# A change to a kernel

A Trainium2 kernel in Tile. Each change is traced through the code before it is run; then its result is given, and at the end why.

## The inputs

From the reference program:

~~~python
D_MODEL = 1024
BATCH = 1
SEQ = 512
DEPTH = 1
DEC_BATCH = 8
DEC_SEQ = 4
PAST_LEN = 1024
PAGE_SIZE = 128
EPS = 1e-6
GLA_HEADS = 4
GLA_DK = D_MODEL // 2 // GLA_HEADS
GLA_DV = D_MODEL // GLA_HEADS
GLA_RANK = 16
GLA_TAU = 16.0
GLA_CHUNK = 64
GLA_SCALE = GLA_DK ** -0.5
DSW_GROUPS = ((128, 1), (512, 4), (2048, 16))
DSW_N_GROUPS = len(DSW_GROUPS)
DSW_HEADS = 4
DSW_HEAD_DIM = 64
DSW_SCALE = DSW_HEAD_DIM ** -0.5
BAND_BLOCK = 128
ROPE_THETA = 10000.0
D_FF = -(-8 * D_MODEL // (3 * 256)) * 256
GLA_QK_W = GLA_HEADS * GLA_DK
GLA_V_W = GLA_HEADS * GLA_DV
DSW_W = DSW_N_GROUPS * DSW_HEADS * DSW_HEAD_DIM
DSW_OUT_W = DSW_HEADS * DSW_HEAD_DIM
IN_SIZES = (GLA_QK_W, GLA_QK_W, GLA_V_W, GLA_V_W, GLA_RANK, DSW_W, DSW_W, DSW_W, D_MODEL, D_MODEL)
IN_W = sum(IN_SIZES)
IN_OFFSETS = tuple(int(o) for o in np.cumsum(IN_SIZES)[:-1])
kernel_name = "gla_dilated_window_hybrid_adaln_step"
_drawn_inputs = setup_inputs
def setup_inputs(seed: int = 0) -> dict:
    key = jax.random.key(seed)
    ks = jax.random.split(key, 24)
    nrm = lambda k, shape, scale: jax.random.normal(k, shape, jnp.float32) * scale
    D = D_MODEL
    kv_shape = lambda win: (DEPTH, DEC_BATCH, min(win, PAST_LEN), 2, DSW_HEADS, DSW_HEAD_DIM)
    return {
        "x_prompt": nrm(ks[0], (BATCH, SEQ, D), 1.0),
        "x_sample": nrm(ks[1], (DEC_BATCH, DEC_SEQ, D), 1.0),
        "state_gla": nrm(ks[2], (DEPTH, DEC_BATCH, GLA_HEADS, GLA_DK, GLA_DV), 1.0),
        "cache_kv_w128": nrm(ks[3], kv_shape(DSW_GROUPS[0][0]), 1.0),
        "cache_kv_w512": nrm(ks[4], kv_shape(DSW_GROUPS[1][0]), 1.0),
        "cache_kv_w2048": nrm(ks[5], kv_shape(DSW_GROUPS[2][0]), 1.0),
        "c_prompt": nrm(ks[6], (BATCH, D), 1.0),
        "c_sample": nrm(ks[7], (DEC_BATCH, D), 1.0),
        "norm1_g": 1.0 + nrm(ks[8], (DEPTH, D), 0.05),
        "norm2_g": 1.0 + nrm(ks[9], (DEPTH, D), 0.05),
        "w_ada": nrm(ks[10], (DEPTH, D, 6 * D), 0.5 * D ** -0.5),
        "b_ada": nrm(ks[11], (DEPTH, 6 * D), 0.02),
        "w_in": nrm(ks[12], (DEPTH, D, IN_W), D ** -0.5),
        "b_in": nrm(ks[13], (DEPTH, IN_W), 0.02),
        "w_alpha2": nrm(ks[14], (DEPTH, GLA_RANK, GLA_QK_W), GLA_RANK ** -0.5),
        "b_alpha2": nrm(ks[15], (DEPTH, GLA_QK_W), 0.1),
        "gla_norm_g": 1.0 + nrm(ks[16], (DEPTH, GLA_DV), 0.05),
        "w_proj_a": nrm(ks[17], (DEPTH, GLA_V_W, D), GLA_V_W ** -0.5),
        "w_proj_b": nrm(ks[18], (DEPTH, DSW_OUT_W, D), DSW_OUT_W ** -0.5),
        "w_out": nrm(ks[19], (DEPTH, D, D), D ** -0.5),
        "w_up": nrm(ks[20], (DEPTH, D, 2 * D_FF), D ** -0.5),
        "w_down": nrm(ks[21], (DEPTH, D_FF, D), D_FF ** -0.5),
        "normf_g": 1.0 + nrm(ks[22], (D,), 0.05),
    }
def setup_inputs(seed=0):
    import zlib
    import numpy as np
    out = dict(_drawn_inputs(seed))
    spreads = {}
    factors = {'norm2_g': 4.054, 'gla_norm_g': 8.0}
    for name, (base, spread) in spreads.items():
        noise = np.random.default_rng([zlib.crc32(name.encode()), seed]).standard_normal(out[name].shape)
        drawn = base * np.exp(spread * noise) if base else spread * noise
        out[name] = __import__('jax').numpy.asarray(drawn.astype(out[name].dtype))
    for name, factor in factors.items():
        out[name] = (out[name] * factor).astype(out[name].dtype)
    return out
~~~

## The kernel

This version passes the check below. Parts that the changes do not touch are left out, as marked.

~~~python
from contextlib import ExitStack
import numpy as np
import concourse.bass as bass
from concourse import mybir
F32 = mybir.dt.float32
F32R = mybir.dt.float32r
AF = mybir.ActivationFunctionType
ALU = mybir.AluOpType
AX = mybir.AxisListType
PSUM = bass.MemoryType.PSUM
D = 1024
NP = 512
NB = 8
NS = 4
T = NP + NB * NS
NH = T // 2
KD = D // 128
DFF = 2816
KF = DFF // 128
PAST = 1024
EPS = 1e-6
OFF = dict(gq=0, gk=512, gv=1024, gr=2048, glr=3072, dq=3088, dk=3856, dv=4624, ga=5392, gb=6416)
NEG = -1.0e30
FT = {}
# ... lines 25 to 27 left out
NFT = len(FT)
CA = {}
# ... lines 30 to 35 left out
NA = _o
CB = ["cos", "sin", "wal4", "glrw", "bvs", "glam", "m12", "pm0", "pm1", "bvg0", "bvg1", "bvd0", "bvd1"]
NRAW = 2112
GB_ORDER = [("gb", m) for m in range(6)] + [("pb", 0), ("pb", 1), ("gb", 6), ("pb", 2), ("pb", 3), ("gb", 7)]
GB_ORDER += [("pb", m) for m in range(4, 8)]
def up_order():
    seq = []
    for m in range(KF):
        seq += [("u1", m), ("u2", m)]
    return seq
def _tables():
    f = np.float32
    half = 32
    inv = (10000.0 ** (-(np.arange(half, dtype=f) / f(half)).astype(np.float64))).astype(f)
    pos = np.concatenate([np.arange(NP, dtype=f), np.tile(PAST + np.arange(NS, dtype=f), NB)])
    ang = (pos[:, None] * inv[None, :]).astype(f).astype(np.float64)
    c, s = np.cos(ang).astype(f).T, np.sin(ang).astype(f).T
    cos = np.concatenate([c, c, c, c], 0)
    sin = np.concatenate([-s, s, -s, s], 0)
    return cos, sin
def prep(inp):
    f = np.float32
    inp = {k: np.asarray(v) for k, v in inp.items()}
    W = inp["w_in"][0]
    A = {}
    x = np.concatenate([inp["x_prompt"][0], inp["x_sample"].reshape(NB * NS, D)], 0)
    A["xT"] = np.ascontiguousarray(x.T.reshape(KD, 128, T))
    def slab(w):
        k, n = w.shape
        return w.reshape(k // 128, 128, n).transpose(1, 0, 2).reshape(128, -1)
    def ft(n, i):
        return W[:, OFF[n] + 128 * i: OFF[n] + 128 * (i + 1)]
# ... lines 68 to 101 left out
    def adap(c0, c1):
        pcs.append(slab(np.concatenate([wa[:, c0:c0 + 128], wa[:, c1:c1 + 128]], 1)))
# ... lines 104 to 113 left out
    def put(n, v):
        a, b = CA[n]
        ca[:v.shape[0], a:b] = v.reshape(v.shape[0], -1)
# ... lines 117 to 151 left out
    put("gms", np.tile(gms, (4, 1)))
# ... lines 153 to 170 left out
    def putb(n, v, c0=0):
        i = CB.index(n)
        cb[i, :v.shape[0], c0:c0 + v.shape[1]] = v
# ... lines 174 to 208 left out
    def kT(cache):
        k = cache[0][:, :, 0]
        r = k.shape[1]
        return k.reshape(NB, r, 2, 2, 64).transpose(3, 4, 0, 2, 1).reshape(128, NB, 2, r)
    def vv(cache):
        return cache[0][:, :, 1].reshape(NB, -1, 256)
# ... lines 215 to 228 left out
    A["rest"] = np.ascontiguousarray(c2[0].reshape(NB, 64, 16, 512)[:, :, 4:])
    return A
OUTS = {
    "y": (KD, 128, T), "sp": (4, 128, 256),
    "kp0": (2, 128, 128), "kp1": (2, 128, 512), "kp2": (2, 128, 512),
    "vp0": (128, 256), "vp1": (128, 4, 256), "vp2": (128, 4, 256),
    "ss": (4, 128, 2048),
    "kn0": (128, NB * 2, 128), "kn1": (4, 128, 16, 128), "kn2": (2, 128, 2080),
    "vn0": (4, 124, 512), "vn1": (4, 127, 2048), "vn2": (4, 64, 2048), "vnew": (96, 256),
    "rest": (NB, 64, 12, 512),
}
def finish(o):
    y = o["y"].reshape(D, T).T
    yp = np.ascontiguousarray(y[:NP]).reshape(1, NP, D)
    ys = np.ascontiguousarray(y[NP:]).reshape(NB, NS, D)
    sp = o["sp"].reshape(1, 1, 4, 128, 256)
    def kp(a):
        n = a.shape[2]
        return a.reshape(4, 64, n).transpose(2, 0, 1)
    def vp(a):
        return a.reshape(NP, 4, 64)
    kvp = [np.stack([kp(o["kp%d" % g]), vp(o["vp%d" % g]) if g else o["vp0"].reshape(128, 4, 64)], 1)[None, None]
           for g in range(3)]
    ss = o["ss"].transpose(1, 0, 2).reshape(128, NB, 4, 256).transpose(1, 2, 0, 3)[None]
    vnew = o["vnew"].reshape(3, NB, NS, 4, 64)
    def kb(a):
        r = a.shape[-1]
        return a.reshape(2, 64, NB, 2, r).transpose(2, 4, 3, 0, 1).reshape(NB, r, 4, 64)
    kn0 = kb(o["kn0"].reshape(128, NB, 2, 128))
    vn0 = o["vn0"].reshape(4, 124, 2, 256).transpose(0, 2, 1, 3).reshape(NB, 124, 4, 64)
    kv0 = np.stack([kn0, np.concatenate([vn0, vnew[0]], 1)], 2)[None]
    k1 = o["kn1"].transpose(1, 0, 2, 3).reshape(128, NB, 2, 4, 128).transpose(0, 1, 2, 4, 3).reshape(128, NB, 2, 512)
    v1 = o["vn1"].reshape(4, 127, 2, 4, 256).transpose(0, 2, 1, 3, 4).reshape(NB, 508, 4, 64)
    kv1 = np.stack([kb(k1), np.concatenate([v1, vnew[1]], 1)], 2)[None]
    k2 = o["kn2"].transpose(1, 0, 2).reshape(128, NB, 2, 4, 65)
    k2 = kb(np.ascontiguousarray(k2.transpose(0, 1, 2, 4, 3)).reshape(128, NB, 2, 260)).reshape(NB, 65, 4, 4, 64)
    v2 = o["vn2"].reshape(4, 64, 2, 4, 256).transpose(0, 2, 1, 3, 4).reshape(NB, 64, 4, 4, 64)
    rest = o["rest"].reshape(NB, 64, 12, 2, 4, 64)
    used = np.stack([k2[:, :64], v2], 3)
    old = np.concatenate([used, rest], 2).reshape(NB, 1024, 2, 4, 64)
    new = np.stack([k2[:, 64], vnew[2]], 2)
    kv2 = np.concatenate([old, new], 1)[None]
    return (yp, ys, sp, kvp[0], kvp[1], kvp[2], ss, kv0, kv1, kv2)
class Body:
    def __init__(self, tc, I, O):
        self.tc, self.nc, self.I, self.O = tc, tc.nc, I, O
        self.lanes = [[], [], []]
        self.late = []
        self.nid = 0
    def t2(self, name="t", dt=F32, pool=None):
        self.nid += 1
        return (pool or self.heap).tile([128, T], dt, tag="t2", name="%s_%d" % (name, self.nid))
    def kv(self, name="kv"):
        self.nid += 1
        return self.kvp.tile([128, NRAW], F32, tag="kv", name="%s_%d" % (name, self.nid))
    def mm(self):
        self.nid += 1
        return self.pmm.tile([128, 2, 512], F32, tag="mm", name="mm_%d" % self.nid)
    def sd(self):
        self.nid += 1
        return self.psd.tile([128, 512], F32, tag="sd", name="sd_%d" % self.nid)
    def c(self, n):
        a, b = CA[n]
        return self.ca[:, a:b]
    def bias(self, n, i):
        j = CA["bft"][0] + FT[(n, i)]
        return self.ca[:, j:j + 1]
    def nbias(self, n, i):
        j = FT[(n, i)]
        return self.nb[:, j:j + 1]
    def cbt(self, n, w=T):
        t = self.t2(n)
        self.nc.sync.dma_start(t[:, :w], self.I["cb"][CB.index(n)][:, :w])
        return t
    def tick(self, n=1):
        for _ in range(n):
            self.pump()
    def pump(self, lanes=None):
        for l in lanes or range(len(self.lanes)):
            q = self.lanes[l]
            while q:
                try:
                    next(q[0])
                    break
                except StopIteration:
                    q.pop(0)
        late, self.late = self.late, []
        for n, fn in late:
            if n <= 0:
                fn()
            else:
                self.late.append((n - 1, fn))
    def drain(self, l):
        while self.lanes[l]:
            self.pump((l,))
    def later(self, fn, n=1):
        self.late.append((n, fn))
    def store(self, dst, src, n=1):
        self.later(lambda: self.nc.sync.dma_start(dst, src), n)
    def act_set(self, i):
        nc = self.nc
        nc.scalar.add_instruction(mybir.InstLoadActFuncSet(name=nc.get_next_instruction_name(), act_func_set_id=i,
                                                           ins=[], outs=[]))
    def w_init(self):
        self.raw = {}
        self.chunks = {}
        self.npiece = 0
        self.nchunk = 0
        self.pos = 0
        self.total = self.I["wst"].shape[0]
    def w_dma(self, upto):
        while self.npiece < min(upto, self.total):
            self.nid += 1
            t = self.rawp.tile([128, 2048], F32, tag="raw", name="raw_%d" % self.npiece)
            self.nc.sync.dma_start(t, self.I["wst"][self.npiece])
            self.raw[self.npiece] = t
            self.npiece += 1
    def w_split(self, upto):
        while self.nchunk <= min(upto, 2 * self.total - 1):
            c = self.nchunk
            p = c // 2
            self.w_dma(p + 1)
            src = self.raw[p][:, (c % 2) * 1024:(c % 2 + 1) * 1024]
            hi = self.hip.tile([128, 1024], F32R, tag="hi", name="hi_%d" % c)
            lo = self.hip.tile([128, 1024], F32R, tag="lo", name="lo_%d" % c)
            self.nc.scalar.copy(hi, src)
            self.nc.vector.tensor_sub(lo, src, hi)
            self.chunks[c] = (hi, lo)
            self.chunks.pop(c - 4, None)
            self.nchunk += 1
            if c % 2 == 1:
                self.raw.pop(p - 3, None)
                self.w_dma(p + 3)
    def w_heap(self, n):
        assert self.pos % 8 == 0
        assert self.nchunk * 8 <= self.pos + 8
        out = []
        b = self.pos
        self.pos += n
        while b < self.pos:
            w = min(4, self.pos - b)
            c, o = divmod(b, 8)
            if c in self.chunks:
# ... lines 372 to 380 left out
            if b % 16 == 0:
                self.w_dma(b // 16 + 2)
        self.nchunk = max(self.nchunk, -(-self.pos // 8))
        return out
    def w_get(self, n):
        b = self.pos
        self.pos += n
        c, o = divmod(b, 8)
        assert (b + n - 1) // 8 == c
        self.w_split(c + 1)
        hi, lo = self.chunks[c]
        return hi[:, o * 128:(o + n) * 128], lo[:, o * 128:(o + n) * 128]
    @staticmethod
    def halves(ps):
        return [ps[:, 0, :NH], ps[:, 1, :NH]]
    def mm_k(self, outs, w, x, first, last):
        wh, wl = w
        xh, xl = x
        nc = self.nc
        for h in range(2):
            nc.tensor.matmul(outs[h], lhsT=wh, rhs=xh[:, h * NH:(h + 1) * NH], start=first, stop=False)
        for h in range(2):
            nc.tensor.matmul(outs[h], lhsT=wh, rhs=xl[:, h * NH:(h + 1) * NH], start=False, stop=False)
        for h in range(2):
            nc.tensor.matmul(outs[h], lhsT=wl, rhs=xh[:, h * NH:(h + 1) * NH], start=False, stop=last)
    def fm_tile(self, X, ws=None):
        ps = self.mm()
        outs = self.halves(ps)
        n = len(X)
        for k in range(n):
            self.mm_k(outs, ws[k] if ws else self.w_get(1), X[k], k == 0, k == n - 1)
        return ps
    @staticmethod
    def two(t):
        return t[:, :].rearrange("p (h n) -> p h n", h=2)
    def split(self, src, name, pool=None):
        hi = self.t2(name + "h", F32R, pool)
        lo = self.t2(name + "l", F32R, pool)
        self.nc.scalar.copy(hi, src)
        self.nc.vector.tensor_sub(lo, src, hi)
        return hi, lo
    def ada_load(self, p):
        t = self.kv("ada")
        self.nc.sync.dma_start(t[:, :2048], self.I["wada"][p])
        return t
    def ada_mm(self, w, psum):
        nc = self.nc
        pa = psum()
        c = self.csil
        for k in range(KD):
            j = k % 4
            nc.tensor.matmul(pa[32 * j:32 * j + 32, :256], lhsT=c[:, 32 * k:32 * k + 32],
                             rhs=w[:, 256 * k:256 * k + 256], start=(k < 4), stop=(k >= 4))
        sb = self.sm.tile([128, 256], F32, tag="adasb", name="adasb_%d" % self.bump(), bufs=2)
        nc.scalar.copy(sb, pa[:, :256])
        return sb, pa
    def ada_sum(self, t):
        sb, pa = t
        nc = self.nc
        sel = self.c("sel")
        nc.tensor.matmul(pa[:, 256:265], lhsT=sb[:, 0:128], rhs=sel, start=True, stop=True)
        nc.tensor.matmul(pa[:, 272:281], lhsT=sb[:, 128:256], rhs=sel, start=True, stop=True)
        return pa[:, 256:288]
    def ada_shift_scale(self, po, A, B, ng, ish, isc, t):
        nc = self.nc
        ba, b1 = self.c("bada"), self.b1
        nc.vector.tensor_scalar(B[:, t, :], po[:, 0:9], ba[:, 8 * ish + t:8 * ish + t + 1], None, op0=ALU.add)
        nc.vector.tensor_scalar(A[:, t, :], po[:, 16:25], b1[:, 8 * isc + t:8 * isc + t + 1], ng[:, t:t + 1],
                                op0=ALU.add, op1=ALU.mult)
    def ada_gate(self, po, G, ig, t):
        nc = self.nc
        ba = self.c("bada")
        for e in range(2):
            i = 8 * ig + t + e
            nc.vector.tensor_scalar(G[:, t + e, :], po[:, 16 * e:16 * e + 9], ba[:, i:i + 1], None, op0=ALU.add)
# ... lines 456 to 475 left out
    def bc(self, v):
        return v.unsqueeze(2).to_broadcast([128, 8, 4])
    def modulate(self, dst, src, A, B, t, c0=0, c1=T):
        nc = self.nc
        e = min(c1, NP)
        nc.scalar.activation(dst[:, c0:e], src[:, c0:e], AF.Identity, bias=B[:, t, 0:1], scale=A[:, t, 0:1])
        if c1 == T:
            s3 = src[:, NP:T].rearrange("p (b s) -> p b s", s=4)
            d3 = dst[:, NP:T].rearrange("p (b s) -> p b s", s=4)
            nc.vector.tensor_mul(d3, s3, self.bc(A[:, t, 1:9]))
            nc.vector.tensor_add(d3, d3, self.bc(B[:, t, 1:9]))
    def rstd(self, psh, scale, eps):
        nc = self.nc
        r = self.t2("rstd")
        for h in range(2):
            nc.scalar.activation(r[:, h * NH:(h + 1) * NH], psh[h], AF.Ln, bias=eps, scale=scale)
        nc.scalar.activation(r, r, AF.Exp, scale=-0.5)
        return r
    def run(self):
        nc, tc, I, O = self.nc, self.tc, self.I, self.O
        with ExitStack() as es:
            P = lambda **k: es.enter_context(tc.tile_pool(**k))
# ... lines 498 to 503 left out
            with ExitStack() as em:
                Q = lambda **k: em.enter_context(tc.tile_pool(**k))
# ... lines 506 to 514 left out
    def startup(self):
        nc, I = self.nc, self.I
        self.w_init()
        self.ca = self.cp.tile([128, NA], F32, name="ca")
# ... lines 519 to 523 left out
        def load(k):
            if k % 5 < 2:
                ada[k] = self.kv("ada")
            else:
                ada[k] = self.rawp.tile([128, 2048], F32, tag="raw", name="ada_%d" % self.bump())
            nc.sync.dma_start(ada[k][:, :2048], I["wada"][k])
            ws[k] = self.t2("ws")
            nc.sync.dma_start(ws[k][:, :384], I["ws"][k])
        for k in range(5):
            load(k)
        self.ones = self.cp.tile([128, 128], F32, name="ones")
        nc.vector.memset(self.ones, 1.0)
        self.eps = self.cp.tile([128, 2], F32, name="eps")
        nc.vector.memset(self.eps[:, 0:1], EPS)
        nc.vector.memset(self.eps[:, 1:2], EPS * 128.0)
        self.b1 = self.cp.tile([128, 48], F32, name="b1")
        nc.vector.tensor_scalar_add(self.b1, self.c("bada"), 1.0)
        self.csil = self.cp.tile([128, 256], F32, name="csil")
# ... lines 542 to 547 left out
        mk = lambda n: self.cp.tile([128, 8, 9], F32, name=n)
        self.A2, self.B2, self.G1, self.G2 = mk("A2"), mk("B2"), mk("G1"), mk("G2")
        A, B = mk("A1"), mk("B1")
        self.hs = self.cp.tile([128, KD, 32], F32, name="hs")
        self.dec = self.cp.tile([128, 4, 8], F32, name="dec")
        self.fac = self.cp.tile([128, 4, 3, 8], F32, name="fac")
        nc.gpsimd.memset(self.fac, 1.0)
        self.h = []
        with self.tc.tile_pool(name="pstart", bufs=1, space=PSUM) as pp:
            acc = lambda: pp.tile([128, 2, 512], F32, tag="acc", bufs=3, name="acc_%d" % self.bump())
            s1 = lambda: pp.tile([128, 512], F32, tag="s1", bufs=2, name="s1_%d" % self.bump())
# ... lines 559 to 561 left out
            def warm(n):
                for _ in range(n):
                    nc.tensor.matmul(pw[:, 0, :128], lhsT=self.ones, rhs=self.ones, start=True, stop=True)
            warm(34)
            sq = [self.t2("sq") for _ in range(KD)]
# ... lines 567 to 572 left out
            for h in range(2):
                nc.tensor.matmul(ps[:, h, :NH], lhsT=self.ones, rhs=ss[:, h * NH:(h + 1) * NH], start=True, stop=True)
            r = self.rstd(self.halves(ps), 1.0 / D, self.eps[:, 0:1])
            wsp = {}
            def early(k):
                (nc.gpsimd if k % 3 == 2 else nc.vector).tensor_mul(x[k], x[k], r)
                wk = ws.pop(k)
                wh, wl = self.t2("wsh", F32R), self.t2("wsl", F32R)
                nc.scalar.copy(wh[:, :384], wk[:, :384])
                nc.gpsimd.tensor_sub(wl[:, :384], wk[:, :384], wh[:, :384])
                wsp[k] = (wh, wl)
            def prep(k, t):
                self.ada_shift_scale(self.ada_sum(t), A, B, self.c("n1g"), 0, 1, k)
                self.modulate(x[k], x[k], A, B, k)
                self.h.append(self.split(x[k], "h"))
                nc.gpsimd.tensor_copy(self.hs[:, k, :], x[k][:, NP:T])
# ... lines 589 to 596 left out
            for k in range(KD):
# ... lines 598 to 608 left out
                for m in range(3):
                    self.mm_k(self.halves(accs[m]), (wh[:, 128 * m:128 * m + 128], wl[:, 128 * m:128 * m + 128]),
                              self.h[k], k == 0, k == KD - 1)
                    if m == 1:
                        t = self.ada_mm(ada.pop(k + 2), s1) if k + 2 < KD else None
            self.w_split(0)
            p2 = [s1(), s1()]
            w = self.gw[0]
# ... lines 617 to 622 left out
            for m in range(3):
                self.kd[m] = self.evac_bias(accs[m], "gk", m)
            self.w_split(1)
            self.lr = self.t2("lr")
            for h in range(2):
                nc.scalar.activation(self.lr[:, h * NH:(h + 1) * NH], p2[h][:, :NH], AF.Identity, bias=self.c("glrb"))
    def bump(self):
        self.nid += 1
        return self.nid
    def evac_bias(self, ps, n, i):
        t = self.t2(n)
        self.nc.scalar.activation(self.two(t), ps[:, :, :NH], AF.Identity, bias=self.bias(n, i))
        return t
    def gates(self):
# ... lines 637 to 645 left out
        for hd in range(4):
            b2 = self.c("ba2")[:, hd:hd + 1]
            ab, mn = self.t2("ab"), self.t2("mn")
            for h in range(2):
                z = self.sd()
                nc.tensor.matmul(z[:, :NH], lhsT=wal[:, 128 * hd:128 * hd + 128], rhs=lr[:, h * NH:(h + 1) * NH],
                                 start=True, stop=True)
                sl = slice(h * NH, (h + 1) * NH)
                nc.scalar.activation(ab[:, sl], z[:, :NH], AF.Abs, bias=b2)
# ... lines 655 to 684 left out
    def gla_head(self, hd):
# ... lines 686 to 695 left out
        for j in range(4):
            s = 128 * j
            nc.tensor.matmul(pa[:, s:s + 64], lhsT=kd[:, s:s + 128], rhs=qg[:, s:s + 64], start=True, stop=True)
            nc.tensor.matmul(pa[:, s + 64:s + 128], lhsT=km[:, s:s + 128], rhs=qg[:, s + 64:s + 128], start=True, stop=True)
        att = self.t2("att")
        nc.vector.tensor_mul(att[:, :NP].rearrange("p (j c) -> p j c", j=4), pa[:, :].rearrange("p (j c) -> p j c", j=4),
                             self.glam[:, 0:128].unsqueeze(1).to_broadcast([128, 4, 128]))
        pq = self.sd()
        nc.tensor.matmul(pq[r, :128], lhsT=kl[:, NP:T], rhs=ident, start=True, stop=True)
        nc.tensor.matmul(pq[r, 128:160], lhsT=kd[:, NP:T], rhs=qg[:, NP:T], start=True, stop=True)
        nc.scalar.copy(self.kls[r, :], pq[r, :128])
        nc.vector.tensor_mul(self.ats[r, :], pq[r, 128:160], self.c("gms")[r, :])
# ... lines 708 to 712 left out
        S = {}
# ... lines 714 to 716 left out
        for j in range(4):
            nc.tensor.matmul(us[j // 2][:, o(j)], lhsT=klt[:, 128 * j:128 * j + 128], rhs=v(j), start=True, stop=True)
        for j in range(4):
            u, t = us[j // 2][:, o(j)], st[j // 2][:, o(j)]
# ... lines 721 to 728 left out
        for half in range(2):
            ps = self.sd()
            hs = slice(128 * half, 128 * half + 128)
            for j in range(4):
                c = slice(128 * j, 128 * j + 128)
                nc.tensor.matmul(ps[:, c], lhsT=v(j)[:, hs], rhs=att[:, c], start=True, stop=(j == 0))
                if j:
                    nc.tensor.matmul(ps[:, c], lhsT=S[j][:, hs], rhs=qp[:, c], start=False, stop=True)
            self.o[2 * hd + half] = self.t2("o")
            nc.scalar.copy(self.o[2 * hd + half][:, :NP], ps)
        self.qg[hd] = None
        yield
    def s0_load(self, i):
        t = self.kv("s0")
        self.nc.sync.dma_start(t[:, :2048], self.I["s0"][i])
        return t
    def gla_sample(self):
# ... lines 746 to 750 left out
        for i in range(4):
            cur = nxt
            nxt = self.s0_load(i + 1) if i < 3 else None
            for bb in range(2):
                b = 2 * i + bb
                for hd in range(4):
                    nc.tensor.matmul(acc[32 * hd:32 * hd + 32, :256], lhsT=self.qgbd[:, hd, b, :],
                                     rhs=cur[:, (bb * 4 + hd) * 256:(bb * 4 + hd + 1) * 256], start=(b == 0), stop=False)
            yield
        for hd in range(4):
            r = slice(32 * hd, 32 * hd + 32)
            nc.tensor.matmul(acc[r, :256], lhsT=self.ats[r, :], rhs=self.vs[r, :], start=False, stop=True)
        ot = self.sm.tile([128, 256], F32, tag="osT", name="osT", bufs=1)
        nc.scalar.copy(ot, acc[:, :256])
# ... lines 765 to 775 left out
    def gla_state(self):
        nc = self.nc
        def load(n):
            hd, half = divmod(n, 2)
            ts = []
            for i in (2 * half, 2 * half + 1):
                t = self.t2("s0")
                src = self.I["s0"][i].rearrange("p (b h v) -> p b h v", b=2, h=4)[:, :, hd, :]
                nc.sync.dma_start(t[:, :512].rearrange("p (b v) -> p b v", b=2), src)
                ts.append(t)
            return ts
# ... lines 787 to 795 left out
        nc.vector.tensor_sub(vl, self.vs, vh)
        yield
        for hd in range(4):
            r = slice(32 * hd, 32 * hd + 32)
            for q, (a, b) in enumerate(((kh, vh), (kh, vl), (kl, vh))):
                d = slice(32 * q, 32 * q + 32)
                nc.scalar.copy(ks[d, 128 * hd:128 * hd + 128], a[r, :])
                nc.scalar.copy(vs[hd // 2][d, 256 * (hd % 2):256 * (hd % 2) + 256], b[r, :])
            if hd == 1:
                yield
        mb = self.c("mb")
        def masked(n):
            hd, half = divmod(n, 2)
            km = self.t2("klm", F32R)
            nc.gpsimd.tensor_mul(km[0:96, :512].rearrange("p (b k) -> p b k", b=4),
                                 ks[0:96, 128 * hd:128 * hd + 128].unsqueeze(1).to_broadcast([96, 4, 128]),
                                 mb[0:96, 4 * half:4 * half + 4].unsqueeze(2).to_broadcast([96, 4, 128]))
            return km
        km = masked(0)
        yield
        for n in range(8):
            hd, half = divmod(n, 2)
            cur, kc = nxt, km
            if n < 7:
                nxt, km = load(n + 1), masked(n + 1)
            for i in range(2):
                u = self.sd()
                for bb in range(2):
                    nc.tensor.matmul(u[:, 256 * bb:256 * bb + 256], lhsT=kc[0:96, 256 * i + 128 * bb:256 * i + 128 * bb + 128],
                                     rhs=vs[hd // 2][0:96, 256 * (hd % 2):256 * (hd % 2) + 256], start=True, stop=True)
                for bb in range(2):
                    b = 4 * half + 2 * i + bb
                    s = cur[i][:, 256 * bb:256 * bb + 256]
                    nc.vector.scalar_tensor_tensor(out=s, in0=s, scalar=self.dec[:, hd, b:b + 1],
                                                   in1=u[:, 256 * bb:256 * bb + 256], op0=ALU.mult, op1=ALU.add)
                dst = self.O["ss"][2 * half + i].rearrange("p (b h v) -> p b h v", b=2, h=4)[:, :, hd, :]
                self.store(dst, cur[i][:, :512].rearrange("p (b v) -> p b v", b=2), 0)
            yield
    def v_sample_k(self, pa, k, b, n):
        j = k % 4
        raw = self.raw[b // 16][:, (b % 16) * 128:(b % 16) * 128 + n]
        self.nc.tensor.matmul(pa[32 * j:32 * j + 32, :n], lhsT=self.hs[:, k, :], rhs=raw, start=(k < 4), stop=(k >= 4))
    def gv_slice(self, n):
        nc = self.nc
        bv = self.cbt("bvg%d" % n, 512)
        pa = self.sd()
        ps = [self.mm(), self.mm()]
        for k in range(KD):
            wh, wl = self.w_get(4)
            self.v_sample_k(pa, k, self.pos - 4, 512)
            if k in (1, 3, 5):
                self.pump()
            for tt in range(4):
                out = ps[tt // 2][:, tt % 2, :]
                xh, xl = (t[:, 128 * tt:128 * tt + 128] for t in self.h[k])
                nc.tensor.matmul(out, lhsT=xh, rhs=wh, start=(k == 0), stop=False)
                nc.tensor.matmul(out, lhsT=xh, rhs=wl, start=False, stop=False)
                nc.tensor.matmul(out, lhsT=xl, rhs=wh, start=False, stop=(k == KD - 1))
        for tt in range(4):
            t = self.t2("v")
            nc.vector.tensor_add(t[:, :512], ps[tt // 2][:, tt % 2, :], bv[:, :512])
            self.v[n].append(t)
        sb = self.t2("vsp")
        nc.scalar.copy(sb[:, :512], pa)
        self.pump()
        q = self.sd()
        for e in range(2):
            hd = 2 * n + e
            r = slice(32 * hd, 32 * hd + 32)
            nc.tensor.matmul(q[r, :256], lhsT=self.c("sel32"), rhs=sb[:, 256 * e:256 * e + 256], start=True, stop=True)
        r = slice(64 * n, 64 * n + 64)
        nc.vector.tensor_add(self.vs[r, :], q[r, :256], self.bvs[r, 0:256])
    def dv_group(self, g):
        nc = self.nc
        pa = self.sd()
        ps = [self.mm(), self.mm()]
        for k in range(KD):
            wh, wl = self.w_get(2)
            self.v_sample_k(pa, k, self.pos - 2, 256)
            if k == 3:
                self.pump()
            for tt in range(4):
                out = ps[tt // 2][:, tt % 2, :256]
                sl = slice(128 * tt, 128 * tt + 128) if g == 0 else slice(tt, NP, 4)
                xh, xl = (t[:, sl] for t in self.h[k])
                nc.tensor.matmul(out, lhsT=xh, rhs=wh, start=(k == 0), stop=False)
                nc.tensor.matmul(out, lhsT=xh, rhs=wl, start=False, stop=False)
                nc.tensor.matmul(out, lhsT=xl, rhs=wh, start=False, stop=(k == KD - 1))
        bv = self.bvd[g // 2][:, 256 * (g % 2):256 * (g % 2) + 256]
        va = []
        for i in range(2):
            t = self.t2("va")
            nc.vector.tensor_add(t[:, :512].rearrange("p (t v) -> p t v", t=2), ps[i][:, :, :256],
                                 bv.unsqueeze(1).to_broadcast([128, 2, 256]))
            va += [t[:, 0:256], t[:, 256:512]]
            if g > 0:
                self.store(self.O["vp%d" % g][:, 2 * i:2 * i + 2, :], t[:, :512].rearrange("p (t v) -> p t v", t=2))
        if g == 0:
            self.store(self.O["vp0"], va[3])
        self.va.append(va)
        sb = self.t2("vsp")
        nc.scalar.copy(sb[:, :256], pa[:, :256])
        self.pump()
        self.pump((0,))
        q = self.sd()
        r = slice(32 * g, 32 * g + 32)
        nc.tensor.matmul(q[r, :256], lhsT=self.c("sel32"), rhs=sb[:, :256], start=True, stop=True)
        nc.vector.tensor_add(self.vsd[r, :], q[r, :256], self.bvs[r, 256:512])
    def rope(self, ps, n, g, pair):
        nc = self.nc
        b = self.bias(n, 2 * g + pair)
        qs = self.t2("qs")
        for q in range(4):
            s = q ^ 1
            nc.scalar.activation(self.two(qs)[32 * q:32 * q + 32], ps[32 * s:32 * s + 32, :, :NH], AF.Identity,
                                 bias=b[32 * s:32 * s + 32])
        out = self.t2("rope")
        nc.vector.scalar_tensor_tensor(out=self.two(out), in0=ps[:, :, :NH], scalar=b, in1=self.two(self.cos),
                                       op0=ALU.add, op1=ALU.mult)
        nc.gpsimd.tensor_mul(qs, qs, self.sin)
        nc.vector.tensor_add(out, out, qs)
        i = 2 * g + pair
        dst = self.qsm if n == "dq" else self.ksm
        nc.gpsimd.tensor_copy(dst[:, i, :], out[:, NP:T])
        if n == "dk":
            if g == 0:
                self.store(self.O["kp0"][pair], out[:, 384:512])
            else:
                self.store(self.O["kp%d" % g][pair], out[:, :512])
        return out
    def attn_pair(self, pair):
        nc = self.nc
        ident = self.c("ident")
        P = {}
        mx = self.sm.tile([128, 2, 12], F32, tag="mx", name="mx%d" % pair, bufs=1)
        own = self.glam[:, 128:256]
        both = self.glam[:, 256:512]
        for e in range(2):
            r = slice(64 * e, 64 * e + 64)
            q0, k0 = self.q[0][pair], self.k[0][pair]
            A, B = self.sd(), self.sd()
            nc.tensor.matmul(A[:, 0:128], lhsT=q0[r, 0:128], rhs=k0[r, 0:128], start=True, stop=True)
            nc.tensor.matmul(A[:, 128:384], lhsT=q0[r, 128:256], rhs=k0[r, 0:256], start=True, stop=True)
            for i in range(2):
                nc.tensor.matmul(B[:, 256 * i:256 * i + 256], lhsT=q0[r, 128 * (i + 2):128 * (i + 3)],
                                 rhs=k0[r, 128 * (i + 1):128 * (i + 3)], start=True, stop=True)
            pa, pb = self.t2("pA"), self.t2("pB")
            nc.vector.tensor_add(pa[:, :384], A[:, :384], self.glam[:, 128:512])
# ... lines 944 to 950 left out
            for g in (1, 2):
                qq, kk = self.q[g][pair], self.k[g][pair]
                C = self.sd()
                for i in range(4):
                    nc.tensor.matmul(C[:, 128 * i:128 * i + 128], lhsT=qq[r, i:NP:4], rhs=kk[r, i:NP:4],
                                     start=True, stop=True)
                pc = self.t2("pC")
                m = self.m12[:, 128 * (g - 1):128 * g]
# ... lines 959 to 971 left out
        M = self.t2("M")
# ... lines 973 to 979 left out
        for i in range(4):
            nc.tensor.matmul(ps[:, 2 * i:2 * i + 2], lhsT=M[0:2, 128 * i:128 * i + 128], rhs=self.c("negi")[0:2, :],
                             start=True, stop=True)
            nc.tensor.matmul(ps[:, 8 + 2 * i:10 + 2 * i], lhsT=M[0:2, i:NP:4], rhs=self.c("negi")[0:2, :],
                             start=True, stop=True)
        nm = self.sm.tile([128, 16], F32, tag="nm", name="nm%d" % pair, bufs=1)
        nc.vector.tensor_copy(nm, ps[:, :16])
        PT = {}
        for e in range(2):
            def ex(t, c0, c1, col):
                nc.scalar.activation(t[:, c0:c1], t[:, c0:c1], AF.Exp, scale=0.125, bias=nm[:, col + e:col + e + 1])
# ... lines 991 to 1037 left out
    def attn_sample(self):
        nc, I, O = self.nc, self.I, self.O
        ident = self.c("ident")
        qbd = [self.cm.tile([128, 32, 32], F32, tag="bd", name="qbd%d" % p, bufs=2) for p in range(2)]
        for p in range(2):
            nc.gpsimd.memset(qbd[p], 0.0)
        def set_q(g):
            for p in range(2):
                for e in range(2):
                    r = slice(64 * e, 64 * e + 64)
                    nc.gpsimd.tensor_copy(qbd[p][r, :, 2 * p + e], self.qsm[r, 2 * g + p, :])
        def new_k(dst, g, b0, nb):
            for p in range(2):
                nc.gpsimd.tensor_copy(dst(p), self.ksm[:, 2 * g + p, 4 * b0:4 * (b0 + nb)].rearrange("p (b s) -> p b s", s=4))
# ... lines 1052 to 1118 left out
        M = self.sm.tile([128, 3, 8], F32, tag="sM", name="sM", bufs=1)
# ... lines 1120 to 1126 left out
        den = self.sm.tile([128, 3, 8], F32, tag="sden", name="sden", bufs=1)
# ... lines 1128 to 1136 left out
        dmr = self.sm.tile([128, 8, 4], F32, tag="dmr", name="dmr", bufs=1)
        nc.vector.tensor_mul(dmr, self.c("dm").unsqueeze(1).to_broadcast([128, 8, 4]),
                             den[:, 0, :].unsqueeze(2).to_broadcast([128, 8, 4]))
        pnc = self.sm.tile([128, 96], F32, tag="pnc", name="pnc", bufs=1)
# ... lines 1141 to 1171 left out
        def load_v(i):
            a, b_, c_ = self.t2("vg0"), self.kv("vg1"), self.kv("vg2")
            nc.sync.dma_start(a[:, :512], I["vg0"][i])
            nc.sync.dma_start(b_[:, :2048], I["vg1"][i])
            nc.sync.dma_start(c_[0:64, :2048], I["vg2"][i])
            return a, b_, c_
# ... lines 1178 to 1180 left out
        for i in range(4):
            v0, v1, v2 = cur
            acc = self.sd()
            for bb in range(2):
                b = 2 * i + bb
                o = slice(256 * bb, 256 * bb + 256)
                cb = slice(128 * (b % 4), 128 * (b % 4) + 128)
                nc.tensor.matmul(acc[:, o], lhsT=pT[0, b // 4][:, cb], rhs=v0[:, o], start=True, stop=False)
                nc.tensor.matmul(acc[:, o], lhsT=pn[b // 4][0:96, cb], rhs=self.vsd[0:96, :], start=False, stop=False)
                for g, vv, kk in ((1, v1, 128), (2, v2, 64)):
                    for s in range(4):
                        lhsT = pT[g, b // 4][0:kk, 128 * (b % 4) + 32 * s:128 * (b % 4) + 32 * s + 32]
                        nc.tensor.matmul(acc[32 * s:32 * s + 32, o], lhsT=lhsT,
                                         rhs=vv[0:kk, (4 * bb + s) * 256:(4 * bb + s + 1) * 256],
                                         start=False, stop=(g == 2))
            nc.sync.dma_start(O["vn0"][i], v0[4:128, :512])
            nc.sync.dma_start(O["vn1"][i], v1[1:128, :2048])
# ... lines 1198 to 1206 left out
            for bb in range(2):
                for p in range(2):
                    nc.tensor.matmul(ps[:, 8 * p + 4 * bb:8 * p + 4 * bb + 4],
                                     lhsT=am[:, 256 * bb + 128 * p:256 * bb + 128 * p + 128], rhs=self.c("rsel"),
                                     start=True, stop=True)
            for p in range(2):
                nc.vector.tensor_copy(self.ob[p][:, NP + 8 * i:NP + 8 * i + 8], ps[:, 8 * p:8 * p + 8])
            yield
    def ob_split(self):
        self.obs = [self.split(self.ob[p], "ob") for p in range(2)]
        self.ob = None
    def gla_norm(self, hd):
# ... lines 1219 to 1225 left out
        for h in range(2):
            nc.tensor.matmul(ps[h][:, :NH], lhsT=self.ones, rhs=s0[:, h * NH:(h + 1) * NH], start=True, stop=True)
        r = self.rstd([p[:, :NH] for p in ps], 1.0 / 256, self.eps[:, 1:2])
        for e in range(2):
            nc.gpsimd.tensor_mul(self.o[2 * hd + e], self.o[2 * hd + e], r)
        yield
    def gla_out(self, j):
        nc = self.nc
        g = self.gr.pop(j)
        e = self.t2("e")
        nc.scalar.activation(e, g, AF.Sigmoid)
        nc.vector.scalar_tensor_tensor(out=g, in0=self.o[j], scalar=self.c("glag")[:, j % 2:j % 2 + 1], in1=g,
                                       op0=ALU.mult, op1=ALU.mult)
        nc.vector.tensor_mul(e, e, g)
        self.oa[j] = self.split(e, "oa")
        self.o[j] = None
    def gla_outs(self, js):
        for n, j in enumerate(js):
            self.gla_out(j)
            if n % 2 == 1 or n >= 4:
                yield
    def sig_evac(self, ps, n, i):
        e = self.t2("sg")
        self.nc.scalar.activation(self.two(e), ps[:, :, :NH], AF.Sigmoid, bias=self.bias(n, i))
        return e
    def mixers(self):
        nc, I, O = self.nc, self.I, self.O
        L0, L1, L2 = self.lanes
        L0.append(self.gates())
        self.pump()
        self.qg, self.gp = {}, {}
        self.kls = self.cm.tile([128, 128], F32, name="kls")
        self.ats = self.cm.tile([128, 32], F32, name="ats")
        self.vs = self.cm.tile([128, 256], F32, name="vs")
        self.vsd = self.cm.tile([128, 256], F32, name="vsd")
        self.qgbd = self.cm.tile([128, 4, 8, 32], F32, tag="bd", name="qgbd", bufs=2)
        nc.gpsimd.memset(self.qgbd, 0.0)
        self.qsm = self.cm.tile([128, 6, 32], F32, name="qsm")
        self.ksm = self.cm.tile([128, 6, 32], F32, name="ksm")
# ... lines 1265 to 1268 left out
        L2.append(self.ada_rest())
        self.pump()
        self.pump()
        for i in range(4):
            ps = self.fm_tile(self.h)
# ... lines 1274 to 1277 left out
            nc.gpsimd.tensor_copy(self.qgbd[:, i].rearrange("p a (b s) -> p (a b) s", s=4)[:, 0:64:9, :],
                                  t[:, NP:T].rearrange("p (b s) -> p b s", s=4))
            self.pump()
        self.bvs = self.cbt("bvs", 512)
        self.glam = self.cbt("glam", 512)
# ... lines 1283 to 1290 left out
        for pair in range(2):
            for g in range(3):
                for n in ("dk", "dq"):
# ... lines 1294 to 1296 left out
                    if (pair, g, n) == (0, 2, "dk"):
                        L1.append(self.gla_sample())
                    self.pump()
        self.drain(0)
        self.drain(1)
# ... lines 1302 to 1316 left out
        for j in range(8):
            ps = self.fm_tile(self.h)
            self.gr[j] = self.evac_bias(ps, "gr", j)
            self.pump()
            if j == 3:
                self.drain(0)
# ... lines 1323 to 1325 left out
        for m in range(2):
            ps = self.fm_tile(self.h)
            sg[m] = self.sig_evac(ps, "ga", m)
            self.pump()
        assert len(self.oa) == 8
        mpa = {}
        for m in range(8):
# ... lines 1333 to 1335 left out
            mpa[m] = t
            self.pump()
            if 1 <= m < 7:
                ps = self.fm_tile(self.h)
                sg[m + 1] = self.sig_evac(ps, "ga", m + 1)
                self.pump()
        self.oa = None
        self.x = [self.t2("x1") for _ in range(KD)]
        self.mg = []
        prev = None
        for n, m in GB_ORDER:
            if n == "gb":
# ... lines 1348 to 1350 left out
                sg[m] = self.sig_evac(ps, "gb", m)
                self.pump()
                if m == 4:
                    self.drain(0)
# ... lines 1355 to 1370 left out
    COLS = ((0, NH), (NH, T))
    def residual(self, ph, G, m, half):
# ... lines 1373 to 1381 left out
        tmp = self.sm.tile([128, 32], F32, tag="rtmp", name="rtmp_%d" % self.bump(), bufs=2)
# ... lines 1383 to 1385 left out
    def sumsq_add(self, m):
        nc = self.nc
        s = self.t2("sq")
        nc.scalar.activation(s, self.x[m], AF.Square)
        if m == 0:
            self.ssq = s
        else:
            nc.gpsimd.tensor_add(self.ssq, self.ssq, s)
    def sumsq_half(self, m, half):
        nc = self.nc
        c0, c1 = self.COLS[half]
        if half == 0:
            self.sqh[m] = self.t2("sq")
        s = self.sqh[m]
        nc.scalar.activation(s[:, c0:c1], self.x[m][:, c0:c1], AF.Square)
        nc.vector.tensor_add(self.ssq[:, c0:c1], self.ssq[:, c0:c1], s[:, c0:c1])
    def last_two(self, X, w6, w7, G, between):
        ps = {6: self.mm(), 7: self.mm()}
        self.sqh = {}
        for half in range(2):
            for m, ws in ((6, w6), (7, w7)):
                out = ps[m][:, half, :NH]
                self.half_tile(out, X, ws, half)
                if (m, half) == (7, 1):
                    between()
                self.residual(out, G, m, half)
                if half:
                    self.nc.gpsimd.tensor_copy(self.xs[:, m, :], self.x[m][:, NP:T])
                self.sumsq_half(m, half)
                if (m, half) == (6, 1):
                    self.last_rstd(0)
    def last_rstd(self, half):
        nc = self.nc
        c0, c1 = self.COLS[half]
        if half == 0:
            self.rst = self.t2("rst")
        s, r = self.ssq, self.rst
        ps = self.sd()
        nc.tensor.matmul(ps[:, :NH], lhsT=self.ones, rhs=s[:, c0:c1], start=True, stop=True)
        nc.scalar.activation(r[:, c0:c1], ps[:, :NH], AF.Ln, bias=self.eps[:, 0:1], scale=1.0 / D)
        nc.scalar.activation(r[:, c0:c1], r[:, c0:c1], AF.Exp, scale=-0.5)
    def half_tile(self, out, X, ws, half, k0=0, k1=None):
        c0, c1 = self.COLS[half]
        n = len(X)
        for k in range(k0, n if k1 is None else k1):
            (wh, wl), (xh, xl) = ws[k], X[k]
            self.nc.tensor.matmul(out, lhsT=wh, rhs=xh[:, c0:c1], start=(k == 0), stop=False)
            self.nc.tensor.matmul(out, lhsT=wh, rhs=xl[:, c0:c1], start=False, stop=False)
            self.nc.tensor.matmul(out, lhsT=wl, rhs=xh[:, c0:c1], start=False, stop=(k == n - 1))
    def mid(self):
        L0, L1, L2 = self.lanes
        nc = self.nc
        self.xs = self.hs
        ws = {}
        for m in range(6):
            ps = self.fm_tile(self.mg, ws=ws.pop(m, None))
            for h in range(2):
                self.residual(ps[:, h, :NH], self.G1, m, h)
            nc.gpsimd.tensor_copy(self.xs[:, m, :], self.x[m][:, NP:T])
            self.sumsq_add(m)
            if m == 3:
                ws[4] = self.w_heap(KD)
                ws[5] = self.w_heap(KD)
                self.ws3 = self.w_heap(8)
            elif m == 4:
                ws[6] = self.w_heap(KD)
                ws[7] = self.w_heap(KD)
            else:
                if m == 5:
                    self.ws3 += self.w_heap(16)
                    self.act_set(6)
            self.pump()
        self.h2 = [None] * KD
        self.xa = [None] * KD
        self.pend = []
        self.last_two(self.mg, ws[6], ws[7], self.G1, lambda: [self.h2_next(k, 0) for k in range(3)])
        self.mg = None
        self.drain(1)
        self.pump()
    def h2_half(self, k, half):
        nc = self.nc
        c0, c1 = self.COLS[half]
        e = min(c1, NP)
        A, B = self.A2, self.B2
        if half == 0:
            self.h2[k] = (self.t2("h2h", F32R), self.t2("h2l", F32R))
            self.xa[k] = self.t2("h2")
        hi, lo = self.h2[k]
        xa, x = self.xa[k], self.x[k]
        nc.vector.scalar_tensor_tensor(out=xa[:, c0:e], in0=x[:, c0:e], scalar=A[:, k, 0:1], in1=self.rst[:, c0:e],
                                       op0=ALU.mult, op1=ALU.mult)
        nc.scalar.activation(hi[:, c0:e], xa[:, c0:e], AF.Identity, bias=B[:, k, 0:1])
        if half == 1:
            if k == 0:
                xs = self.xs
                v = lambda t: t[:, :, 1:9].unsqueeze(3).to_broadcast([128, KD, 8, 4])
                x4 = xs[:, :, :].rearrange("p k (b s) -> p k b s", s=4)
                nc.gpsimd.tensor_mul(xs, xs, self.rst[:, NP:T].unsqueeze(1).to_broadcast([128, KD, 32]))
                nc.gpsimd.tensor_mul(x4, x4, v(A))
                nc.gpsimd.tensor_add(x4, x4, v(B))
            nc.gpsimd.tensor_copy(hi[:, NP:T], self.xs[:, k, :])
            nc.gpsimd.tensor_sub(lo[:, NP:T], self.xs[:, k, :], hi[:, NP:T])
        def rest():
            nc.vector.scalar_tensor_tensor(out=lo[:, c0:e], in0=xa[:, c0:e], scalar=B[:, k, 0:1], in1=hi[:, c0:e],
                                           op0=ALU.add, op1=ALU.subtract)
        return rest
    def h2_next(self, k, half):
        self.pend.append(self.h2_half(k, half))
        if len(self.pend) > 1:
            self.pend.pop(0)()
    def up_evac(self, n, m, halves, hs=(0, 1)):
        nc = self.nc
        if n == "u1" and hs[0] == 0:
            self.su[m] = self.t2("su")
        t = self.su[m]
        for h in hs:
            sl = slice(h * NH, (h + 1) * NH)
            if n == "u1":
                nc.scalar.activation(t[:, sl], halves[h], AF.Silu)
            else:
                nc.vector.tensor_mul(t[:, sl], halves[h], t[:, sl])
        if n == "u2" and hs[-1] == 1:
            self.act[m] = self.split(self.su.pop(m), "act", self.heap2 if m < 7 else None)
    def ffn(self):
        nc, I, O = self.nc, self.I, self.O
        L0, L1, L2 = self.lanes
        self.act = [None] * KF
        self.su = {}
        uo = up_order()
        ps3 = [[t] for t in self.halves(self.mm()) + [self.mm()[:, 0, :NH]]]
        ws = self.ws3
        for half in range(2):
            for k in range(0 if half else 3, KD):
                self.h2_next(k, half)
            self.pend.pop(0)()
            if half == 1:
                for i in range(3):
                    self.up_evac(*uo[i], ps3[i], (0,))
                    ps3[i].append(self.sd()[:, :NH])
                self.w_split(self.pos // 8 + 1)
            c0, c1 = self.COLS[half]
            seq = [(k, m) for k in range(KD) for m in range(3)]
            seq = [(0, 0), (0, 1), (1, 0), (1, 1), (0, 2), (1, 2)] + seq[6:]
            for k, m in seq:
                hi, lo = self.h2[k]
                wh, wl = ws[3 * k + m]
                out = ps3[m][half]
                nc.tensor.matmul(out, lhsT=wh, rhs=hi[:, c0:c1], start=(k == 0), stop=False)
                nc.tensor.matmul(out, lhsT=wl, rhs=hi[:, c0:c1], start=False, stop=False)
                nc.tensor.matmul(out, lhsT=wh, rhs=lo[:, c0:c1], start=False, stop=(k == KD - 1))
                if (half, k, m) == (0, 2, 0):
                    self.last_rstd(1)
        h2 = self.h2
        self.h2 = self.xa = self.ws3 = None
        self.rst = self.ssq = self.sqh = ws = None
        L0.append(self.copy_rest())
        for i in range(3):
            self.up_evac(*uo[i], ps3[i], (1,))
        for i in range(3, 2 * KF):
            ps = self.fm_tile(h2)
            self.up_evac(*uo[i], self.halves(ps))
            self.pump()
        h2 = None
        act = self.act
        ws = []
        L1.append(self.last_weights(ws))
        for m in range(7):
            ps = self.fm_tile(act)
            for h in range(2):
                self.residual(ps[:, h, :NH], self.G2, m, h)
            self.sumsq_add(m)
            nc.scalar.mul(self.x[m], self.x[m], self.c("nfg")[:, m:m + 1])
            if m == 6:
                self.act_set(6)
            self.pump()
        while any(self.lanes) or self.late:
            self.pump()
        def out(half):
            c0, c1 = self.COLS[half]
            x7 = self.x[7][:, c0:c1]
            nc.scalar.mul(x7, x7, self.c("nfg")[:, 7:8])
            for i in range(8):
                eng = nc.gpsimd if i % 3 == 2 else nc.vector
                eng.tensor_mul(self.x[i][:, c0:c1], self.x[i][:, c0:c1], self.rst[:, c0:c1])
                (nc.scalar if i % 2 and half else nc.sync).dma_start(O["y"][i][:, c0:c1], self.x[i][:, c0:c1])
        pss = [self.mm()[:, 0, :NH] for _ in range(2)]
        self.sqh = {}
        for half in range(2):
            ps = pss[half]
# ... lines 1575 to 1597 left out
    def copy_rest(self):
        for b in range(NB):
            for hf in range(2):
                self.nc.sync.dma_start(self.O["rest"][b, 32 * hf:32 * hf + 32], self.I["rest"][b, 32 * hf:32 * hf + 32])
                yield
def build(tc, I, O):
    Body(tc, I, O).run()
def kernel(**inputs):
    import concourse.bacc as _bacc
    import concourse.tile as _tile
    from concourse.bass_utils import run_bass_kernel_spmd as _run
    nc = _bacc.Bacc("TRN2", target_bir_lowering=False, num_devices=1)
    arrays, I, O = {}, {}, {}
    for name, a in prep(inputs).items():
        arrays["in_%s_dram" % name] = a
        I[name] = nc.dram_tensor("in_%s_dram" % name, a.shape, F32, kind="ExternalInput").ap()
    for name, shape in OUTS.items():
        O[name] = nc.dram_tensor("out_%s_dram" % name, shape, F32, kind="ExternalOutput").ap()
# ... lines 1616 to 1620 left out
~~~

## The check

Each version is built for the chip and then run in the instruction-level simulator with its race detector on. The run must end, and the outputs must be finite and agree with the reference within bounds. A version can fail by a data race, a semaphore race, a deadlock, NaN or inf, wrong values, a read of memory that it has not written, or a refusal by the build. The simulator fills memory that was never written with NaN and refuses most reads of bytes that still belong to an earlier tile. Tile gives a tile its slot at its first write; tiles of one tag take their slots in the order in which the code first writes them, while other ready work may be reordered; a deadlock over slots is found when the kernel is built.

## Change 1, to the kernel above

~~~diff
--- before.py
+++ after.py
@@ -274,6 +274,7 @@
         self.tc, self.nc, self.I, self.O = tc, tc.nc, I, O
         self.lanes = [[], [], []]
         self.late = []
+        self.ahead = True
         self.nid = 0
     def t2(self, name="t", dt=F32, pool=None):
         self.nid += 1
@@ -304,6 +305,8 @@
         for _ in range(n):
             self.pump()
     def pump(self, lanes=None):
+        if self.ahead:
+            self.w_split(self.pos // 8 + 1)
         for l in lanes or range(len(self.lanes)):
             q = self.lanes[l]
             while q:
@@ -841,10 +844,10 @@
         pa = self.sd()
         ps = [self.mm(), self.mm()]
         for k in range(KD):
+            if k in (2, 4, 6):
+                self.pump()
             wh, wl = self.w_get(4)
             self.v_sample_k(pa, k, self.pos - 4, 512)
-            if k in (1, 3, 5):
-                self.pump()
             for tt in range(4):
                 out = ps[tt // 2][:, tt % 2, :]
                 xh, xl = (t[:, 128 * tt:128 * tt + 128] for t in self.h[k])
@@ -870,10 +873,10 @@
         pa = self.sd()
         ps = [self.mm(), self.mm()]
         for k in range(KD):
+            if k == 4:
+                self.pump()
             wh, wl = self.w_get(2)
             self.v_sample_k(pa, k, self.pos - 2, 256)
-            if k == 3:
-                self.pump()
             for tt in range(4):
                 out = ps[tt // 2][:, tt % 2, :256]
                 sl = slice(128 * tt, 128 * tt + 128) if g == 0 else slice(tt, NP, 4)
@@ -1436,6 +1439,7 @@
         L0, L1, L2 = self.lanes
         nc = self.nc
         self.xs = self.hs
+        self.ahead = False
         ws = {}
         for m in range(6):
             ps = self.fm_tile(self.mg, ws=ws.pop(m, None))
@@ -1523,6 +1527,7 @@
                     self.up_evac(*uo[i], ps3[i], (0,))
                     ps3[i].append(self.sd()[:, :NH])
                 self.w_split(self.pos // 8 + 1)
+                self.ahead = True
             c0, c1 = self.COLS[half]
             seq = [(k, m) for k in range(KD) for m in range(3)]
             seq = [(0, 0), (0, 1), (1, 0), (1, 1), (0, 2), (1, 2)] + seq[6:]
~~~

### Trace

1. The hunks, in order.
   - `__init__` adds the Python flag `self.ahead = True`.
   - `pump` calls `self.w_split(self.pos // 8 + 1)` before the lanes. This touches tags `raw`, `hi`, `lo`, the ACT copy and the DVE subtract.
   - `gv_slice` moves its pumps from after `w_get(4)` at k = 1, 3, 5 to before it at k = 2, 4, 6.
   - `dv_group` moves its pump from k = 3 to the head of k = 4.
   - `mid` clears the flag at its start.
   - `ffn` sets it after its own `w_split`, in half 1.

2. Does the pump ask for chunks that the old code did not? The next `w_get` has b = pos, c = pos // 8, and calls `w_split(c + 1)`, the same argument. With pos = 32 the pump asks for chunk 5; the following `w_get` also asks for 5 and its while loop does nothing. So `hi`, `lo` and `raw` keep their order of first writes; the writes only move ahead of lane work.

3. Can an early split need a slot whose last matmul is not yet written? After an 8-block `fm_tile` that starts at an aligned pos, pos = 8j, and all matmuls on chunk j-1 are already emitted. Splitting j+1 before the lanes then demands no more live chunks than splitting it in the next `w_get`. With pos = 8j + 2 (a two-block `pb` tile), the preceding `w_get` already split j+1. The depth of `hip` is in lines left out, but the demand is unchanged.

4. `gv_slice`, where `wh, wl` would be held. Take relative pos 0: k = 0 gives 4, k = 1 gives 8. Under the old placement the k = 1 pump would now split chunk 2 while the matmuls on chunk 0 were still unwritten. In the new text the k = 1 matmuls are emitted first, then k = 2 pumps at pos 8. The middle trip k = 4 pumps at 16 and k = 6 at 24; k = 7 ends at 32. The pump after the loop splits with no held weights. Three pumps remain three.

5. `dv_group`: four trips of two blocks reach pos 8 after k = 3. The pump at the head of k = 4 follows all matmuls of k = 3. k = 7 ends at 16. Its later `self.pump((0,))` asks for the same chunk again and splits nothing.

6. `v_sample_k` reads `self.raw[b // 16]`. Could an early `raw.pop(p - 3, None)` remove it? The split reaches at most chunk pos//8 + 1, and the next `w_get` reaches that too before the read. The popped piece lies at least two behind the one read. Closed by the argument of step 2.

7. New order on engines: `nc.scalar.copy(hi, src)` and `tensor_sub(lo, src, hi)` now precede lane instructions. Operands and memories are those already used. Tile generates the semaphores, so the DMA to ACT to DVE to PE dependencies follow the accesses.

8. First pumps: `startup` ends with `w_split(1)`. The first printed pump in `mixers` asks for at least chunk 1 at pos 0 and nothing beyond the next `w_get`. The hidden parts of `startup` and `mixers` are not guessed at.

9. `w_heap` asserts `self.nchunk * 8 <= self.pos + 8`. A pump at aligned pos leaves nchunk = pos/8 + 2, which would break that if `w_heap` came next. In `mid`, let P be the starting pos. The last `mixers` pump leaves P/8 + 1; the m = 0 tile moves pos to P + 8, so the count is within bounds. The m = 3 tile ends at P + 32, its last `w_get` having split index P/8 + 4: nchunk = P/8 + 5, and 8 times that is exactly pos + 8. The flag is off, so the pumps at m = 0 to 5 add nothing and the heap calls at m = 4 and 5 keep their old state.

10. `ffn`: the flag returns after `self.w_split(self.pos // 8 + 1)` and after the printed heap calls. The up tiles after the first three use `w_get`. For `fm_tile(act)`, 22 blocks move pos from 0 to 22 mod 8 = 6, then 4, 2, 0; step 3 covers partial chunks. At the end of the stream `min(upto, 2 * self.total - 1)` stops the loop. `last_weights` is left out: were it to call `w_heap` straight after an aligned pump, the assertion of step 9 would stop the build. No printed line shows that call.

11. Weighing: no printed access loses its order or its data. The riskiest new access is the split in the pumps of `gv_slice`, closed by moving `self.pump()` ahead of `wh, wl = self.w_get(4)`. The main residue is the heap assertion through the unseen `last_weights`. The forecast is a pass.

Verdict before the run: it passes the check (chance of passing: 66 in 100).

### Result

The version passed the check.

## Why change 1 passed

A near version deadlocked:

~~~text
DeadlockException: Deadlock detected!
Tile hi_29_2923 (needed by I-2925, InstTensorCopy from kernel.py::357) is waiting for a slot of tag 'hi' of pool 'hip' (bufs=2); all of that tag's slots are held by hi_27_2746, hi_28_2841.
Tile sd_363_2940 (needed by I-2943, InstMatmult from kernel.py::943) is waiting for a slot of tag 'sd' of pool 'psd' (bufs=4); all of that tag's slots are held by sd_355_2880, sd_359_2929, sd_360_2930, sd_362_2939.
If the tiles on a line above must be live at the same time, raise bufs= for their tag or give some of them another tag.
  line 1621, in kernel: with _tile.TileContext(nc) as tc:
~~~

From that version to this one:

~~~diff
--- before.py
+++ after.py
@@ -845,8 +845,8 @@
         ps = [self.mm(), self.mm()]
         for k in range(KD):
+            if k in (2, 4, 6):
+                self.pump()
             wh, wl = self.w_get(4)
             self.v_sample_k(pa, k, self.pos - 4, 512)
-            if k in (1, 3, 5):
-                self.pump()
             for tt in range(4):
                 out = ps[tt // 2][:, tt % 2, :]
@@ -874,8 +874,8 @@
         ps = [self.mm(), self.mm()]
         for k in range(KD):
+            if k == 4:
+                self.pump()
             wh, wl = self.w_get(2)
             self.v_sample_k(pa, k, self.pos - 2, 256)
-            if k == 3:
-                self.pump()
             for tt in range(4):
                 out = ps[tt // 2][:, tt % 2, :256]
~~~

The place easiest to break is a pump between `wh, wl = self.w_get(4)` and the matmuls that read those halves. `pump` now runs `w_split(self.pos // 8 + 1)`. In `gv_slice` the second trip leaves the position at 8 relative to the slice start, so a pump there asks for relative chunk 2. The message gives `hip` two `hi` slots, so chunk 2 must take chunk 0's slot, while the second trip's matmuls on chunk 0 are not yet written. `if k in (2, 4, 6):` before `w_get` puts those matmuls first; `if k == 4:` does the same in `dv_group`, where four trips of two blocks also reach 8.

The near version pumped inside that gap. Its message fits that: `hi_29` waits while `hi_27`, two chunks before it, and `hi_28` hold both slots. The copy, I-2925, stands before I-2943, a lane matmul waiting for an `sd` slot. Likely the matmuls that free `hi_27` stood behind that lane work, and some `sd` holder needed later work; the message does not name those links, nor which of the two functions was running. Apart from the direct calls in `startup` and `ffn`, the printed lines of the original kernel split only inside `w_get`, after the previous block's matmuls were written. The slot rule comes from the message and the stated build check.

On a chip. No chip run of this version is shown, and a pass in the simulator leaves that open.

The trace in hindsight. The forecast was right. Steps 4 and 5 both place the pump after every matmul on the chunk whose slot is taken. The positions 8, 16, 24 and 32, the heap sum P + 40 = pos + 8, and the remainders 6, 4, 2, 0 all recount correctly.

Step 3 left the depth of `hip` open; the message gives 2 for `hi`, and its unchanged-demand argument holds at that depth. Step 8 left parts of `startup` and `mixers` unseen, and step 10 left `last_weights` open; the pass settles that no heap assertion stopped the build.

To carry over. When a change makes a pump or callback allocate the next buffer of a small rotating pool, check each call site for a buffer already fetched whose readers are not yet written, and count whether the new allocation needs that buffer's slot.
